# A change to a kernel

A Trainium2 kernel in raw Bass for eight cores. Each change is traced through the code before it is run; then its result is given, and at the end why.

## The reference

~~~python
import math
import jax, jax.numpy as jnp
from jax import lax
import numpy as np
D_MODEL = 1024
BATCH = 16
SEQ = 2048
DEPTH = 2
MEM_TOKENS = 256
HEAD_DIM = 64
MIX_WIDTH = D_MODEL
MLA_WIDTH = MIX_WIDTH // 2
MEM_WIDTH = MIX_WIDTH // 4
CONV_CH = MIX_WIDTH - MLA_WIDTH - MEM_WIDTH
N_MLA_HEADS = MLA_WIDTH // HEAD_DIM
N_MEM_HEADS = MEM_WIDTH // HEAD_DIM
QK_NOPE_DIM = 64
QK_ROPE_DIM = 32
QK_HEAD_DIM = QK_NOPE_DIM + QK_ROPE_DIM
V_HEAD_DIM = HEAD_DIM
Q_LORA_RANK = D_MODEL // 4
KV_LORA_RANK = D_MODEL // 8
CONV_K = 3
IN_SPLITS = (Q_LORA_RANK, KV_LORA_RANK, QK_ROPE_DIM, MEM_WIDTH, CONV_CH, CONV_CH, CONV_CH)
IN_PROJ_WIDTH = sum(IN_SPLITS)
D_FF = 2816
N_EXPERTS = 8
TOP_K = 2
EXPERT_FF = D_FF // TOP_K
N_DENSE = (DEPTH + 1) // 2
N_MOE = DEPTH // 2
Q_BLOCK = 128
ROPE_THETA = 10000.0
EPS = 1e-6
kernel_name = 'hybrid_mla_mem_shortconv_moe'
def rms_norm(x, g):
    xf = x.astype(jnp.float32)
    y = xf * lax.rsqrt(jnp.mean(xf * xf, axis=-1, keepdims=True) + EPS)
    return (y * g.astype(jnp.float32)).astype(x.dtype)
def rope_tables(seq, dtype):
    inv = 1.0 / (ROPE_THETA ** (jnp.arange(0, QK_ROPE_DIM, 2, dtype=jnp.float32) / QK_ROPE_DIM))
    ang = jnp.arange(seq, dtype=jnp.float32)[:, None] * inv[None, :]
    return jnp.cos(ang)[:, None, :].astype(dtype), jnp.sin(ang)[:, None, :].astype(dtype)
def apply_rope(x, cos, sin):
    x1, x2 = jnp.split(x, 2, axis=-1)
    return jnp.concatenate([x1 * cos - x2 * sin, x2 * cos + x1 * sin], axis=-1)
def causal_block_attention(q, k, v):
    B, S, H, Dq = q.shape
    nb = S // Q_BLOCK
    scale = 1.0 / math.sqrt(Dq)
    qb = q.reshape(B, nb, Q_BLOCK, H, Dq).transpose(1, 0, 2, 3, 4)
    kpos = jnp.arange(S)
    neg = jnp.finfo(jnp.float32).min
    def block(args):
        qi, start = args
        s = jnp.einsum('bqhd,bkhd->bhqk', qi, k).astype(jnp.float32) * scale
        qpos = start + jnp.arange(Q_BLOCK)
        s = jnp.where(kpos[None, :] <= qpos[:, None], s, neg)
        p = jax.nn.softmax(s, axis=-1).astype(v.dtype)
        return jnp.einsum('bhqk,bkhd->bqhd', p, v)
    out = lax.map(block, (qb, jnp.arange(nb) * Q_BLOCK))
    return out.transpose(1, 0, 2, 3, 4).reshape(B, S, H, v.shape[-1])
def causal_short_conv(u, w):
    C = u.shape[-1]
    return lax.conv_general_dilated(u, w[:, None, :], window_strides=(1,), padding=[(CONV_K - 1, 0)],
                                    dimension_numbers=('NWC', 'WIO', 'NWC'), feature_group_count=C)
def swiglu(h, w_gu, w_down):
    g, u = jnp.split(h @ w_gu, 2, axis=-1)
    return (jax.nn.silu(g) * u) @ w_down
def moe_swiglu(h, w_router, w_gu, w_down):
    logits = (h @ w_router).astype(jnp.float32)
    top_val, top_idx = lax.top_k(logits, TOP_K)
    top_w = jax.nn.softmax(top_val, axis=-1)
    combine = jnp.einsum('bsk,bske->bse', top_w,
                         jax.nn.one_hot(top_idx, N_EXPERTS, dtype=jnp.float32)).astype(h.dtype)
    y = jnp.zeros_like(h)
    for e in range(N_EXPERTS):
        y = y + combine[..., e:e + 1] * swiglu(h, w_gu[e], w_down[e])
    return y
def hybrid_mixer(h, mem_n, cos, sin, w_in, g_q_lat, w_q_up, g_kv_lat, w_kv_up, g_q_mla, g_k_mla,
                 w_mem_kv, g_q_mem, g_k_mem, conv_w, g_out, w_out):
    B, S, _ = h.shape
    H = N_MLA_HEADS
    z = h @ w_in
    offs = np.cumsum(IN_SPLITS)[:-1].tolist()
    q_lat, kv_lat, k_pe, q_mem, gate_b, gate_c, u = jnp.split(z, offs, axis=-1)
    q = (rms_norm(q_lat, g_q_lat) @ w_q_up).reshape(B, S, H, QK_HEAD_DIM)
    kv = (rms_norm(kv_lat, g_kv_lat) @ w_kv_up).reshape(B, S, H, QK_NOPE_DIM + V_HEAD_DIM)
    k_nope, v = kv[..., :QK_NOPE_DIM], kv[..., QK_NOPE_DIM:]
    q_nope = rms_norm(q[..., :QK_NOPE_DIM], g_q_mla[:QK_NOPE_DIM])
    q_pe = apply_rope(rms_norm(q[..., QK_NOPE_DIM:], g_q_mla[QK_NOPE_DIM:]), cos, sin)
    k_nope = rms_norm(k_nope, g_k_mla[:QK_NOPE_DIM])
    k_pe = apply_rope(rms_norm(k_pe, g_k_mla[QK_NOPE_DIM:])[:, :, None, :], cos, sin)
    qf = jnp.concatenate([q_nope, q_pe], axis=-1)
    kf = jnp.concatenate([k_nope, jnp.broadcast_to(k_pe, (B, S, H, QK_ROPE_DIM))], axis=-1)
    o_mla = causal_block_attention(qf, kf, v).reshape(B, S, MLA_WIDTH)
    km, vm = jnp.split(mem_n @ w_mem_kv, 2, axis=-1)
    M = mem_n.shape[1]
    km = rms_norm(km.reshape(B, M, N_MEM_HEADS, HEAD_DIM), g_k_mem)
    vm = vm.reshape(B, M, N_MEM_HEADS, HEAD_DIM)
    qm = rms_norm(q_mem.reshape(B, S, N_MEM_HEADS, HEAD_DIM), g_q_mem)
    s = jnp.einsum('bshd,bmhd->bhsm', qm, km).astype(jnp.float32) * (1.0 / math.sqrt(HEAD_DIM))
    p = jax.nn.softmax(s, axis=-1).astype(vm.dtype)
    o_mem = jnp.einsum('bhsm,bmhd->bshd', p, vm).reshape(B, S, MEM_WIDTH)
    o_conv = gate_b * causal_short_conv(gate_c * u, conv_w)
    a, b = MLA_WIDTH, MLA_WIDTH + MEM_WIDTH
    o = jnp.concatenate([rms_norm(o_mla, g_out[:a]), rms_norm(o_mem, g_out[a:b]),
                         rms_norm(o_conv, g_out[b:])], axis=-1)
    return o @ w_out
def setup_inputs(seed: int = 0) -> dict:
    key = jax.random.key(seed)
    ks = jax.random.split(key, 24)
    f32 = jnp.float32
    def nrm(k, shape, fan_in):
        return jax.random.normal(k, shape, f32) * (fan_in ** -0.5)
    def gain(k, shape):
        return 1.0 + 0.02 * jax.random.normal(k, shape, f32)
    L = DEPTH
    return {
        'x': jax.random.normal(ks[0], (BATCH, SEQ, D_MODEL), f32),
        'mem': jax.random.normal(ks[1], (BATCH, MEM_TOKENS, D_MODEL), f32),
        'g_mix': gain(ks[2], (L, D_MODEL)),
        'w_in': nrm(ks[3], (L, D_MODEL, IN_PROJ_WIDTH), D_MODEL),
        'g_q_lat': gain(ks[4], (L, Q_LORA_RANK)),
        'w_q_up': nrm(ks[5], (L, Q_LORA_RANK, N_MLA_HEADS * QK_HEAD_DIM), Q_LORA_RANK),
        'g_kv_lat': gain(ks[6], (L, KV_LORA_RANK)),
        'w_kv_up': nrm(ks[7], (L, KV_LORA_RANK, N_MLA_HEADS * (QK_NOPE_DIM + V_HEAD_DIM)), KV_LORA_RANK),
        'g_q_mla': gain(ks[8], (L, QK_HEAD_DIM)),
        'g_k_mla': gain(ks[9], (L, QK_HEAD_DIM)),
        'g_mem': gain(ks[10], (L, D_MODEL)),
        'w_mem_kv': nrm(ks[11], (L, D_MODEL, 2 * MEM_WIDTH), D_MODEL),
        'g_q_mem': gain(ks[12], (L, HEAD_DIM)),
        'g_k_mem': gain(ks[13], (L, HEAD_DIM)),
        'conv_w': nrm(ks[14], (L, CONV_K, CONV_CH), CONV_K),
        'g_out': gain(ks[15], (L, MIX_WIDTH)),
        'w_out': nrm(ks[16], (L, MIX_WIDTH, D_MODEL), MIX_WIDTH),
        'g_ffn': gain(ks[17], (L, D_MODEL)),
        'w_dense_gu': nrm(ks[18], (N_DENSE, D_MODEL, 2 * D_FF), D_MODEL),
        'w_dense_down': nrm(ks[19], (N_DENSE, D_FF, D_MODEL), D_FF),
        'w_router': nrm(ks[20], (N_MOE, D_MODEL, N_EXPERTS), D_MODEL),
        'w_expert_gu': nrm(ks[21], (N_MOE, N_EXPERTS, D_MODEL, 2 * EXPERT_FF), D_MODEL),
        'w_expert_down': nrm(ks[22], (N_MOE, N_EXPERTS, EXPERT_FF, D_MODEL), EXPERT_FF),
    }
def reference(x, mem, g_mix, w_in, g_q_lat, w_q_up, g_kv_lat, w_kv_up, g_q_mla, g_k_mla, g_mem,
              w_mem_kv, g_q_mem, g_k_mem, conv_w, g_out, w_out, g_ffn, w_dense_gu, w_dense_down,
              w_router, w_expert_gu, w_expert_down):
    cos, sin = rope_tables(x.shape[1], x.dtype)
    for l in range(DEPTH):
        h = rms_norm(x, g_mix[l])
        mem_n = rms_norm(mem, g_mem[l])
        x = x + hybrid_mixer(h, mem_n, cos, sin, w_in[l], g_q_lat[l], w_q_up[l], g_kv_lat[l], w_kv_up[l],
                             g_q_mla[l], g_k_mla[l], w_mem_kv[l], g_q_mem[l], g_k_mem[l], conv_w[l],
                             g_out[l], w_out[l])
        h = rms_norm(x, g_ffn[l])
        if l % 2 == 0:
            x = x + swiglu(h, w_dense_gu[l // 2], w_dense_down[l // 2])
        else:
            x = x + moe_swiglu(h, w_router[l // 2], w_expert_gu[l // 2], w_expert_down[l // 2])
    return x
~~~

## The kernel

This version passes the check below. Parts that the changes do not touch are left out, as marked.

~~~python
import math
import numpy as np
import concourse.bass as bass
import concourse.mybir as mybir
from concourse.bass_utils import run_bass_kernel_spmd
F32 = mybir.dt.float32
BF16 = mybir.dt.bfloat16
I32 = mybir.dt.int32
U32 = mybir.dt.uint32
U8 = mybir.dt.uint8
ALU = mybir.AluOpType
AF = mybir.ActivationFunctionType
AX = mybir.AxisListType
NCORES = 8
SEQ_PER_CORE = 2
S = 2048
D = 1024
KC = 8
TB = 512
NTB = S // TB
MEMT = 256
EPS = 1e-6
NH = 8
NMH = 4
EFF = 1408
NJ = EFF // 128
# ... lines 27 to 33 left out
NSL = 4
NOTK = 1
NPC = 88
NXR = 4
NTOK = SEQ_PER_CORE * S
NE = 8
EB = 256
NBLK = 2 * NTOK // EB + NE - 1
REG = NTOK // EB + 1
HROW = 1056
DUMPB = NE * REG
HSROWS = DUMPB * EB
GRPS = ((0, 3), (3, 6), (6, 9), (9, 11))
DGRPS = ((0, 6), (6, 11))
NCOLT = 1 + len(GRPS) + len(DGRPS)
SKIP = 1 << 27
class Op:
    __slots__ = ("q", "sem", "fn", "deps", "qidx", "semidx", "waits", "signal", "sigval", "clock", "inc")
class Prog:
    QUEUES = ("pe", "act", "dve", "pool", "sp")
    NDMA = 12
    def __init__(self):
        self.ops = []
        self.qops = {q: [] for q in self.QUEUES}
# ... lines 58 to 62 left out
    def add(self, q, fn, reads=(), writes=(), dma=False):
        op = Op()
        op.q = q
        op.fn = fn
        op.signal = False
        op.waits = []
        deps = set()
# ... lines 70 to 73 left out
        for k in reads:
            w = self.lastw.get(k)
            if w is not None:
                deps.add(w)
        for k in writes:
            w = self.lastw.get(k)
            if w is not None:
                deps.add(w)
            for r in self.readers.get(k, ()):
                deps.add(r)
        for k in reads:
            self.readers.setdefault(k, []).append(op)
# ... lines 86 to 88 left out
        if dma:
            rr = self.dma_rr.get(q, 0)
            op.sem = "dma_%s_%d" % (q, rr % self.NDMA)
            self.dma_rr[q] = rr + 1
            op.inc = 16
            op.signal = True
            prev = self.last_on_sem.get(op.sem)
            if prev is not None:
                deps.add(prev)
        else:
            op.sem = q
            op.inc = 1
        self.last_on_sem[op.sem] = op
        deps.discard(op)
        op.deps = deps
        op.qidx = len(self.qops[q])
        op.semidx = self.semcount.get(op.sem, 0)
        self.semcount[op.sem] = op.semidx + 1
        self.qops[q].append(op)
        self.ops.append(op)
        return op
    def fence(self, exclude=()):
        for _ in range(2):
            lasts = [o for o in self.last_on_sem.values() if o not in exclude]
            for q in self.QUEUES:
                op = self.add(q, None, (), ())
                for l in lasts:
                    if l is not op:
                        op.deps.add(l)
    def finalize(self):
        clocks = {q: {} for q in self.QUEUES}
        for op in self.ops:
            clk = clocks[op.q]
            need = {}
            for d in op.deps:
                if d.sem == op.q:
# ... lines 125 to 128 left out
                if clk.get(d.sem, -1) >= d.semidx:
                    continue
                cur = need.get(d.sem)
                if cur is None or cur.semidx < d.semidx:
                    need[d.sem] = d
            if need:
                clk = dict(clk)
                for d in need.values():
                    d.signal = True
                    for s, v in d.clock.items():
                        if clk.get(s, -1) < v:
                            clk[s] = v
                    if clk.get(d.sem, -1) < d.semidx:
                        clk[d.sem] = d.semidx
                clocks[op.q] = clk
                op.waits = list(need.values())
            op.clock = clk
        cnt = {}
        for op in self.ops:
# ... lines 148 to 158 stand in the diff
            ins = op.fn(e)
            if op.signal:
                ins.then_inc(sems[op.sem], op.inc)
class PsumPool:
    def __init__(self, n):
        self.free = list(n)
    def alloc(self):
        assert self.free, "psum exhausted"
        return self.free.pop(0)
    def release(self, b):
        self.free.append(b)
class Arena:
    BASE = 8320
    END = 229376
    def __init__(self, nc):
        self.nc = nc
        self.cur = self.BASE
        self.n = 0
        self.off = {}
    def alloc(self, name, shape, dt, at=None):
        nbytes = int(np.prod(shape[1:])) * (2 if dt == BF16 else 4)
        nbytes = (nbytes + 63) // 64 * 64
        if at is None:
            off = self.cur
            self.cur += nbytes
        else:
            off = at
        assert off + nbytes <= self.END, ("sbuf overflow", name, off, nbytes)
        self.n += 1
        self.off[name] = off
        return self.nc.alloc_sbuf_tensor_at("%s_%d" % (name, self.n), list(shape), dt, offset=off)
def build_program(cfg=None):
    cfg = cfg or {}
    nc = bass.Bass("TRN2", target_bir_lowering=False, dynamic_dma_scratch_size=8192)
    for fn, why in ((getattr(nc, "allow_low_precision", None), "bf16 matmul operands, fp32 accumulation"),
                    (getattr(nc, "allow_non_contiguous_dma", None), "weight re-layout")):
        if fn is not None:
            try:
                fn(why)
            except Exception:
                pass
    P = Prog()
    PS = PsumPool(range(3, 8))
    def din(name, shape):
        return nc.dram_tensor(name, list(shape), F32, kind="ExternalInput").ap()
    x_d = din("x", [SEQ_PER_CORE, S, D])
    mem_d = din("mem", [SEQ_PER_CORE, MEMT, D])
    win_d = din("w_in", [2, D, WIN_COLS])
    wq_d = din("w_q", [2, 256, 768])
    wkv_d = din("w_kv", [2, 128, 1024])
    wmem_d = din("w_mem_kv", [2, D, 512])
    wout_d = din("w_out", [2, D, D])
    wdgu_d = din("w_dense_gu", [1, D, 5632])
    wdd_d = din("w_dense_down", [1, 2816, D])
    wr_d = din("w_router", [1, D, 8])
    wegu_d = din("w_expert_gu_t", [NE * EFF, 2048])
    wed_d = din("w_expert_down", [NE * EFF, D])
    grep_d = din("g_rep", [2, 128, 2 * D + 64])
    gains_d = din("gains", [2, 128, NG])
    y_d = nc.dram_tensor("y", [NTOK + 128, D], F32, kind="ExternalOutput").ap()
    hs_d = nc.dram_tensor("hs_rows", [NTOK + 128, HROW], BF16).ap()
    id_d = nc.dram_tensor("slot_ids", [HSROWS, 1], I32).ap()
    id_flat = id_d.rearrange("r f -> (r f)")
    id_u8 = id_d.bitcast(U8).rearrange("r f -> (r f)")
    gub_d = nc.dram_tensor("gu_bf", [NE * EFF, 2048], BF16).ap()
    dnb_d = nc.dram_tensor("dn_bf", [NE * EFF, D], BF16).ap()
    gub_u8 = gub_d.bitcast(U8).rearrange("r f -> (r f)")
    dnb_u8 = dnb_d.bitcast(U8).rearrange("r f -> (r f)")
    rt_d = nc.dram_tensor("rope_rows", [4, 128, 16, 32], BF16).ap()
    xs_d = nc.dram_tensor("xs_rows", [NTOK, D], F32).ap()
# ... lines 229 to 231 left out
    ps = [None, None, None] + [nc.alloc_psum_tensor("psb%d" % i, [128, 512], F32) for i in range(3, 8)]
    def PK(b):
        return "ps%d" % b
    A = Arena(nc)
# ... lines 236 to 251 left out
    rpos = [A.alloc("rpos%d" % i, [128, 4], I32) for i in range(2)]
    rmask = [A.alloc("rmask%d" % i, [128, 16], BF16) for i in range(2)]
    pidx = A.alloc("pidx", [128, 8], F32)
    rid = A.alloc("rid", [128, NTOK // 128], I32)
    gains = A.alloc("gains", [128, 2, NG], F32)
    gx = A.alloc("gx", [128, 2, 2], F32)
# ... lines 258 to 294 stand in the diff
    oev = [A.alloc("oev%d" % i, [128, TB], F32) for i in range(1)]
    orc = [A.alloc("orc%d" % i, [128, 4], F32) for i in range(2)]
    otk = [A.alloc("otk%d" % i, [128, 4, 768], BF16) for i in range(NOTK)]
    h2T = [A.alloc("h2T%d" % i, [128, KC, 128], BF16) for i in range(2)]
    xT = [A.alloc("xT%d" % i, [128, 4, 128], F32, at=A.off["h2T%d" % i]) for i in range(2)]
    gBf = A.alloc("gBf", [128, D], F32)
    rtab = [A.alloc("rtab%d" % i, [128, 16, 32], BF16) for i in range(4)]
    MIX_END = A.cur
    K0 = A.off["kfT"]
    mssp = A.alloc("mssp", [128, 8], F32)
    MIX_END = A.cur
    def mem_bufs(tag, base):
        tok = A.alloc("memtok" + tag, [128, D], F32, at=base)
# ... lines 308 to 314 left out
    zrow0 = A.alloc("zrow0", [128, HROW], BF16, at=K0 + 41088)
    dmp0 = A.alloc("dmp0", [128, 2, 128, 2], I32, at=K0 + 41088 + 2112)
    itmp = [A.alloc("itmp%d" % i, [128, 16, 16], F32, at=K0 + 8192 + i * 1024) for i in range(3)]
    iint = A.alloc("iint", [128, 16, 16], I32, at=K0 + 8192 + 3 * 1024)
    costb = A.alloc("costb", [128, 16, 16], F32, at=K0 + 32768)
    sintb = A.alloc("sintb", [128, 16, 16], F32, at=K0 + 32768 + 1024)
    gpe2 = A.alloc("gpe2", [128, 2, 64], F32, at=K0 + 32768 + 2048)
    colidx = A.alloc("colidx", [128, 128], F32, at=K0 + 32768 + 2560)
    rtab1 = [A.alloc("rtab1%d" % i, [128, 16, 32], BF16, at=K0 + 36928 + i * 1024) for i in range(4)]
    pos16 = A.alloc("pos16", [128, 16], F32, at=K0 + 8192 + 4 * 1024)
# ... lines 325 to 333 stand in the diff
    ssb = [A.alloc("ssb%d" % i, [128, TB], F32) for i in range(2)]
    dw = [A.alloc("dw%d" % i, [128, NJ, 512], BF16) for i in range(NDW)]
    MB1 = mem_bufs("b", A.cur)
# ... lines 337 to 344 stand in the diff
    sse = [A.alloc("sse%d" % i, [128, EB], F32) for i in range(2)]
    ysb = [A.alloc("ysb%d" % i, [128, D], F32) for i in range(3)]
    wsel = [A.alloc("wsel%d" % i, [128, 2], F32) for i in range(2)]
    wtmp = [A.alloc("wtmp%d" % i, [128, 2, 8], F32) for i in range(2)]
    thr = A.alloc("thr", [128, 8, 16], F32)
    cge = A.alloc("cge", [128, 8, 16], F32)
    csm = A.alloc("csm", [128, 8, 8], F32)
    bi = A.alloc("bi", [128, NBLK], F32)
    bge = A.alloc("bge", [128, NBLK, 8], F32)
    ehot = A.alloc("ehot", [128, NBLK, 8], F32)
    idx = [A.alloc("idx%d" % i, [128, 2], I32) for i in range(4)]
    bsm = A.alloc("bsm", [128, 6, NBLK], F32)
# ... lines 357 to 362 stand in the diff
    def MM(out, lhsT, rhs, start, stop, r, w):
        P.add("pe", lambda e: e.matmul(out, lhsT, rhs, start=start, stop=stop), r, w)
    def TR(out, in_, r, w, idn=None):
        idn = ident[:] if idn is None else idn
        P.add("pe", lambda e: e.transpose(out, in_, idn), r, w)
    load = {"act": 0.0, "dve": 0.0, "pool": 0.0}
# ... lines 369 to 373 left out
    def ACT(out, in_, func, r, w, scale=1.0, bias=0.0, accum=None):
        cost("act", in_)
        if accum is None:
# ... lines 377 to 379 left out
    def TS(out, in0, s1, s2, op0, op1, r, w, q="dve"):
        cost(q, in0)
        if op1 is None:
            P.add(q, lambda e: e.tensor_scalar(out, in0, s1, None, op0), r, w)
        else:
            P.add(q, lambda e: e.tensor_scalar(out, in0, s1, s2, op0, op1), r, w)
# ... lines 386 to 391 left out
    def MEMSET(ap, val, w, q="dve"):
        P.add(q, lambda e: e.memset(ap, val), (), w)
    def CP(out, in_, r, w):
        cost("dve", in_)
        P.add("dve", lambda e: e.tensor_copy(out, in_), r, w)
# ... lines 397 to 399 left out
    def SCAT(out, idx, in_, r, w, add=False):
        off = bass.IndirectOffsetOnAxis(ap=idx, axis=0)
        if add:
            return P.add("pool", lambda e: e.indirect_dma_start(out=out, out_offset=off, in_=in_, in_offset=None,
                                                                compute_op=ALU.add), r, w, dma=True)
        return P.add("pool", lambda e: e.indirect_dma_start(out=out, out_offset=off, in_=in_, in_offset=None),
                     r, w, dma=True)
    nreg = [0]
    def RDMA(out, src, size, ncopy, col, r, w):
        def fn(e):
            nreg[0] += 1
            with e.register("ro%d" % nreg[0]) as rg:
                e.reg_load(rg, col)
                v = e.snap(rg, donate=True).with_bounds(min_val=0, max_val=src.shape[0] - size)
                ap = src[bass.DynSlice(v, size)].rearrange("(s p f) -> p s f", s=ncopy, p=128)
                return e.dma_start(out=out, in_=ap, bounds_check="skip_entire_dma")
        return P.add("sp", fn, r, w, dma=True)
    def DMA(q, out, in_, r, w):
        return P.add(q, lambda e: e.dma_start(out=out, in_=in_), r, w, dma=True)
# ... lines 419 to 423 left out
    def EV(out, in_, r, w, scale=None):
        if load["act"] <= load["dve"]:
            ACT(out, in_, AF.Copy, r, w, scale=1.0 if scale is None else scale)
        elif scale is None:
            CP(out, in_, r, w)
        else:
            TS(out, in_, scale, None, ALU.mult, None, r, w)
    tabops = []
    def emit_init():
# ... lines 433 to 440 left out
        P.add("pool", lambda e: e.iota(base8[:], [[REG * EB, 8]], base=0, channel_multiplier=0,
                                       allow_small_or_imprecise_dtypes=True), (), ["base8"])
        emit_mixer_weights(0)
        DMA("sp", gains[:], gains_d.rearrange("l p g -> p l g"), (), ["gains"])
        DMA("sp", wr_sb[:], wr_d[0].rearrange("(k p) e -> p k e", p=128), (), ["wr_sb"])
        TS(ident[:], colidx[:], pidx[:, 0:1], None, ALU.is_equal, None, ["colidx", "pidx"], ["ident"])
        TS(cmask[:], colidx[:], pidx[:, 0:1], -30000.0, ALU.is_lt, ALU.mult, ["colidx", "pidx"], ["cmask"])
        CP(identb[:], ident[:], ["ident"], ["identb"])
        TS(umat[:], colidx[:], pidx[:, 0:1], None, ALU.is_gt, None, ["colidx", "pidx"], ["umat"])
        MEMSET(onesb[:], 1.0, ["onesb"])
        MEMSET(macc[:], 0.0, ["macc"])
        MEMSET(epsc[:], EPS, ["epsc"])
        MEMSET(ones256[:], 1.0 / 256, ["ones256"])
        MEMSET(ones128[:], 1.0 / 128, ["ones128"])
        MEMSET(blk64[:], 0.0, ["blk64"])
        MEMSET(blk64[0:64, 0:64], 1.0 / 64, ["blk64"])
        MEMSET(blk64[64:128, 64:128], 1.0 / 64, ["blk64"])
        DMA("sp", gpe2[:], grep_d[:, :, 2 * D:2 * D + 64].rearrange("l p g -> p l g"), (), ["gpe"])
# ... lines 459 to 595 left out
    NT = SEQ_PER_CORE * NTB
# ... lines 597 to 833 left out
        for nm, fn, n in (("A", itA, 4), ("B", itB, 4), ("C", itC, 3), ("Z", itZ, 4), ("D", itD, 4), ("K", itK, 4),
                          ("Eq", itEq, 4), ("Ek", itEk, 4), ("U", itU, 2), ("V", itV, 2), ("W", itW, 2)):
# ... lines 836 to 842 left out
    def out_items(l, g):
# ... lines 844 to 939 left out
        def itR(j0):
# ... lines 941 to 984 left out
            pos = R[:, 96:112].rearrange("p (j b) -> p j b", j=2)
# ... lines 986 to 1001 left out
        for nm, fn, n in (("ON", itON, 4), ("OT", itOT, 3), ("O", itO, 4)):
# ... lines 1003 to 1051 left out
        def __init__(self, items, pre=0):
# ... lines 1053 to 1087 left out
    def groups_of(g):
# ... lines 1089 to 1091 left out
        while i < len(ch):
            cap = 1024 if len(groups) % 2 == 0 else 512
            pos = 0
            grp = []
            while i < len(ch) and pos + ch[i]["n"] <= cap and pos % 512 + ch[i]["n"] <= 512:
# ... lines 1097 to 1099 left out
                grp.append(c)
                i += 1
            groups.append((grp, pos))
# ... lines 1103 to 1105 left out
    def attention(l, g, side):
# ... lines 1107 to 1110 left out
        ng = len(groups)
# ... lines 1112 to 1115 left out
        def front(i):
# ... lines 1117 to 1121 left out
            used = set()
            for c in grp:
                h, pos, n = c["h"], c["pos"], c["n"]
                bk = sk[pos // 512]
                used.add(bk)
                if c["kind"] == "mla":
                    MM(S_[:, pos:pos + n], kfT[0:96, c["slot"], h, c["kb"] * 128:(c["kb"] + 1) * 128],
                       qT[p][0:96, h, c["q0"]:TB], True, not c["diag"],
                       [("kfT", c["slot"], c["kb"])] + [("qT", p, j) for j in range(c["q0"] // 128, 4)], [bk])
                    if c["diag"]:
                        MM(S_[:, pos:pos + 128], identb[:], cmask[:], False, True, ["identb", "cmask"], [bk])
                else:
                    cc, r0 = h // 2, (h % 2) * 64
                    MM(S_[:, pos:pos + n], kmT[s][r0:r0 + 64, cc, c["kb"] * 128:(c["kb"] + 1) * 128],
                       qmT[r0:r0 + 64, cc, :], True, True, [("kmT", s), "qmT"], [bk])
            ACT(PT[:, 0:tot], S_[:, 0:tot], AF.Exp, sorted(used), [pk])
            last_act[0] = P.ops[-1]
        def back(i):
# ... lines 1140 to 1144 left out
            for c in grp:
                hk = (c["kind"], c["h"])
                h, pos, n, q0 = c["h"], c["pos"], c["n"], c["q0"]
# ... lines 1148 to 1150 left out
                if c["kind"] == "mla":
                    MM(ps[b][0:65, q0:TB], Vaug[:, c["slot"] * 4 + c["kb"], h, :], PT[:, pos:pos + n], c["first"], c["last"],
                       [("Vaug", c["slot"], c["kb"]), "Vone", pk], [PK(b)])
                    col = h * 64
                else:
                    MM(ps[b][0:65, :], vmaug[s][:, c["kb"], h, :], PT[:, pos:pos + n], c["first"], c["last"],
                       [("vm", s), ("vm1", s), pk], [PK(b)])
                    col = 512 + h * 64
                if c["last"]:
# ... lines 1160 to 1166 left out
                    def fin(ov=ov, ok=ok, rc=rc, col=col):
# ... lines 1168 to 1175 left out
                        P.add("dve", lambda e, o=rc[:], i_=v[:, :, 64]: e.reciprocal(o, i_), [PK(bb)], [rck])
# ... lines 1177 to 1179 left out
                    deferred.append([2, fin])
# ... lines 1181 to 1187 left out
        for i in range(ng):
# ... lines 1189 to 1191 left out
            side.upto((side.n * (i + 1)) // ng)
            tick()
        for i in range(max(0, ng - LA), ng):
            back(i)
            tick()
        while deferred:
# ... lines 1198 to 1203 stand in the diff
            while True:
                n0 = len(P.ops)
                end = next(it, "END") == "END"
                memops.extend(P.ops[n0:])
                if end:
                    break
                yield
    def lasts_of(ops):
        lasts = {}
        for o in ops:
            lasts[o.sem] = o
        return list(lasts.values())
    def setup_item():
        n0 = len(P.ops)
        emit_rope_tables()
        guard[0] = lasts_of(P.ops[n0:]) + tabops
# ... lines 1220 to 1222 left out
    def vone_item():
        MEMSET(Vaug[:, :, :, 64:65], 1.0, ["Vone"], q="pool")
        P.ops[-1].deps.update(guard[0])
        return
        yield
    def emit_mixer_layer(l):
# ... lines 1229 to 1231 left out
        for g in range(NT):
            if g + 1 < NT:
                order.append(("p", g + 1))
            if g > 0:
                order.append(("o", g - 1))
        order.append(("o", NT - 1))
        for kind, g in order:
            for j in range(4):
                uses.append(xsrc(l, g, j))
        for _ in range(NXR - 1):
# ... lines 1242 to 1245 left out
        for tag, x_ in start_items[0] + start_items[1]:
            if tag == "C0" and l == 0:
                opening.append(setup_item())
            if tag == "Z0":
                opening.append(vone_item())
            if tag == "B2" and l == 0:
                opening.append(mem_l0())
            opening.append(x_)
        PS.free = [3, 4, 5, 6, 7]
        Sched(opening).drain()
        assert len(PS.free) == 5
        PS.free = [5, 6, 7]
        if l == 0:
            guard[0] = guard[0] + lasts_of(memops)
        for g in range(NT):
            if g == NTB:
                guard[0] = []
            split = g + 1 < NT and (g + 1) % NTB == 0 and NSL == NTB
            parts = arrange(l, g - 1 if g > 0 else None, g + 1 if g + 1 < NT else None, split)
            items = parts[0]
            post = [x_ for _, x_ in parts[1]] if len(parts) > 1 else []
            lo = (l * NT + g) * NPC // (2 * NT)
            hi = (l * NT + g + 1) * NPC // (2 * NT)
            for n_, i in enumerate(range(lo, hi)):
                def pc(i=i):
                    emit_precast(i)
                    yield
# ... lines 1273 to 1284 stand in the diff
        P.add("pool", lambda e: e.iota(bi[:], [[1, NBLK]], base=0, channel_multiplier=0,
                                       allow_small_or_imprecise_dtypes=True), (), ["bi"])
        K = ["csm"]
        bC = PS.alloc()
        MM(ps[bC][:, 0:8], onesb[:], macc[:], True, True, ["onesb", "macc"], [PK(bC)])
        CP(csm[:, 0, :], ps[bC][:, 0:8], [PK(bC)], K)
# ... lines 1291 to 1294 left out
        for i, sh in enumerate((1, 2, 4)):
            dst = 2 + i
            CP(csm[:, dst, 0:sh], csm[:, src, 0:sh], K, K)
# ... lines 1298 to 1301 left out
        TT(bge[:], bi[:].unsqueeze(2).to_broadcast([128, NBLK, 8]),
           csm[:, 4, :].unsqueeze(1).to_broadcast([128, NBLK, 8]), ALU.is_ge, K + ["bi"], ["bge"])
        B = ["bsm"]
        RSUM(bsm[:, 0, :], bge[:], ["bge"], B)
        TT(ehot[:], iota8[:].unsqueeze(1).to_broadcast([128, NBLK, 8]),
           bsm[:, 0, :].unsqueeze(2).to_broadcast([128, NBLK, 8]), ALU.is_equal, B + ["iota8"], ["ehot"])
        TT(bge[:], ehot[:], csm[:, 6, :].unsqueeze(1).to_broadcast([128, NBLK, 8]), ALU.mult, K + ["ehot"], ["bge"])
        RSUM(bsm[:, 1, :], bge[:], ["bge"], B)
        TT(bsm[:, 2, :], bsm[:, 1, :], bi[:], ALU.add, B + ["bi"], B)
        TS(bsm[:, 3, :], bsm[:, 0, :], 7.5, None, ALU.is_gt, None, B, B)
# ... lines 1312 to 1318 stand in the diff
        STT(bsm[:, 2, :], bsm[:, 5, :], float(EFF * 2048), bsm[:, 4, :], ALU.mult, ALU.add, B, B)
        for i, (a, b_) in enumerate(GRPS):
            TS(tabf[:, :, 1 + i], bsm[:, 1, :], float(a * 128 * 4096), None, ALU.add, None, B, ["tabf"])
        for i, (a, b_) in enumerate(DGRPS):
            TS(tabf[:, :, 1 + len(GRPS) + i], bsm[:, 2, :], float(a * 128 * 2048), None, ALU.add, None, B, ["tabf"])
        CP(tabi[:], tabf[:], ["tabf"], ["tabi"])
    def emit_experts():
        IDS = [("ids", g, c) for g in range(NTOK // 128) for c in range(2)] + ["idfill"]
        HRW = [("hrow", g) for g in range(NTOK // 128 + 1)]
        GUB = [("gub", i_) for i_ in range(NPC)]
        DNB = [("dnb", i_) for i_ in range(NPC)]
        outs = []
        Y0 = [("y0", g) for g in range(NTOK // 128)]
        def load(b):
            w2 = b % 2
            for i, (a, b_) in enumerate(GRPS):
                RDMA(GU[w2][:, a:b_, :].bitcast(U8), gub_u8, (b_ - a) * 128 * 4096, b_ - a, tabi[0:1, b, 1 + i:2 + i],
                     ["tabi"] + GUB, [("GU", w2, i)])
            for i, (a, b_) in enumerate(DGRPS):
                c = 1 + len(GRPS) + i
                RDMA(DN[w2][:, a:b_, :].bitcast(U8), dnb_u8, (b_ - a) * 128 * 2048, b_ - a, tabi[0:1, b, c:c + 1],
                     ["tabi"] + DNB, [("DN", w2, i)])
        def loadh(b):
            h3, i4 = b % 3, b % 4
            def fn(e):
                nreg[0] += 1
                with e.register("ro%d" % nreg[0]) as rg:
                    e.reg_load(rg, tab0[0:1, b:b + 1])
                    v = e.snap(rg, donate=True).with_bounds(min_val=0, max_val=(HSROWS - EB) * 4)
                    return e.dma_start(out=idx[i4][:].bitcast(U8),
                                       in_=id_u8[bass.DynSlice(v, EB * 4)].rearrange("(p s) -> p s", p=128))
            P.add("act", fn, ["tab0"] + IDS, [("idx", i4)], dma=True)
            for s_ in range(2):
                off = bass.IndirectOffsetOnAxis(ap=idx[i4][:, s_:s_ + 1], axis=0)
                P.add("pool", lambda e, s_=s_, off=off: e.indirect_dma_start(out=hb[h3][:, s_, :].bitcast(U32), out_offset=None, in_=hs_d.bitcast(U32),
                                                                             in_offset=off),
                      [("idx", i4)] + HRW, [("hb", h3, s_)], dma=True)
        def transp(b):
            h3, p2 = b % 3, b % 2
            for q in range(2):
                bT = PS.alloc()
                pv = ps[bT][:].bitcast(BF16)
                for ki in range(4):
                    k = q * 4 + ki
                    for s_ in range(2):
                        o = ki * EB + s_ * 128
                        P.add("pe", lambda e, o=pv[:, o:o + 128], i=hb[h3][:, s_, k * 128:(k + 1) * 128]:
                              e.transpose(o, i, identb[:]), [("hb", h3, s_), "identb"], [PK(bT)])
                TT(hTe[p2][:, q * 4:(q + 1) * 4, :], pv.rearrange("p (k t) -> p k t", k=4),
                   gains[:, 1, G_FFN + q * 4:G_FFN + (q + 1) * 4].unsqueeze(2).to_broadcast([128, 4, EB]), ALU.mult,
                   [PK(bT), "gains"], [("hTe", p2, q)])
                PS.release(bT)
            TT(wtmp[p2][:], hb[h3][:, :, D:D + 16].bitcast(F32),
# ... lines 1372 to 1376 left out
        load(0)
        load(1)
        transp(0)
        yi = 0
        for b in range(NBLK):
# ... lines 1382 to 1387 stand in the diff
                for half in range(2):
                    for k in range(KC):
                        MM(ps[bg][:, half * EB:(half + 1) * EB], GU[p2][:, j, k * 256 + half * 128:k * 256 + half * 128 + 128],
                           hTe[p2][:, k, :], k == 0, k == KC - 1, [("GU", p2, gi), ("hTe", p2, k // 4)], [PK(bg)])
                si = j % 2
                ACT(sse[si][:], ps[bg][:, 0:EB], AF.Silu, [PK(bg)], [("sse", si)])
                TT(Ae[p2][:, j, :], sse[si][:], ps[bg][:, EB:2 * EB], ALU.mult, [("sse", si), PK(bg)], [("Ae", p2, j)])
                PS.release(bg)
            if b + 1 < NBLK:
                transp(b + 1)
            for s_ in range(2):
                y3 = yi % 3
                yi += 1
                for half in range(2):
                    bO = PS.alloc()
                    for j in range(NJ):
                        gi = next(i for i, (a, b_) in enumerate(DGRPS) if a <= j < b_)
                        MM(ps[bO][:], Ae[p2][:, j, s_ * 128:(s_ + 1) * 128], DN[p2][:, j, half * 512:(half + 1) * 512],
                           j == 0, j == NJ - 1, [("Ae", p2, j), ("DN", p2, gi)], [PK(bO)])
                    dst = ysb[y3][:, half * 512:(half + 1) * 512]
                    if half == 0:
                        ACT(dst, ps[bO][:], AF.Copy, [PK(bO), ("wsel", p2)], [("ysb", y3)], scale=wsel[p2][:, s_:s_ + 1])
                    else:
                        TS(dst, ps[bO][:], wsel[p2][:, s_:s_ + 1], None, ALU.mult, None, [PK(bO), ("wsel", p2)],
                           [("ysb", y3)])
# ... lines 1413 to 1423 stand in the diff
        wgu = wdgu_d[0]
        ui, j = (i // NJ) % 2, i % NJ
        gc0, uc0 = ui * EFF, 2816 + ui * EFF
        sl = i % NGU
        for o, c0 in ((0, gc0), (128, uc0)):
# ... lines 1429 to 1435 stand in the diff
            deps.update(P.readers.get(k, ()))
        n0 = len(P.ops)
        load_gu(0)
        load_gu(1)
        load_ht(0, 0)
        load_ht(0, 1)
        for o in P.ops[n0:]:
            o.deps.update(deps)
    gun = [2]
    def emit_ffn(s, prefetch_l=None, side=None):
# ... lines 1446 to 1448 left out
        for ui in range(2):
            gc0, uc0, dr0 = ui * EFF, 2816 + ui * EFF, ui * EFF
            for j in range(NJ):
                i = (s * 2 + ui) * NJ + j
                sl = i % NGU
# ... lines 1454 to 1456 left out
                if ui == 0 and 2 <= j < 10:
                    for b in range(2 * (j - 2), 2 * (j - 2) + 2):
                        row = s * S + b * 128
                        op = DMA("sp", XF[:, b, :], xs_d[row:row + 128, :], [("xs", row // 128)], [("XF", b, 0), ("XF", b, 1)])
                        op.deps.add(P.qops["act"][-1])
                if side is not None:
                    next(side, None)
                if j == NJ - 3:
                    for half in range(2):
                        DMA("pool", dw[half][:], wd[dr0:dr0 + EFF, half * 512:(half + 1) * 512]
                            .rearrange("(j p) n -> p j n", p=128), (), [("dw", half)])
                for t in range(NTB):
                    if t == 2 and side is not None:
                        next(side, None)
# ... lines 1471 to 1480 stand in the diff
                    PS.release(bg)
                    TT(ABUF[:, j, t * TB:(t + 1) * TB], ssb[si][:], ps[bu][:], ALU.mult, [("ssb", si), PK(bu)],
                       [("A", j, t)])
                    PS.release(bu)
            if prefetch_l is not None and ui == 1:
                emit_mixer_weights(prefetch_l, prefetch=True)
            for half in range(2):
                hs = slice(half * 512, (half + 1) * 512)
                for b in range(16):
                    bo = PS.alloc()
                    for j in range(NJ):
                        MM(ps[bo][:], ABUF[:, j, b * 128:(b + 1) * 128], dw[half][:, j, :], j == 0, j == NJ - 1,
# ... lines 1493 to 1495 left out
                    if ui == 1 and half == 1:
                        row = s * S + b * 128
                        DMA("sp", xs_d[row:row + 128, :], XF[:, b, :], [("XF", b, 0), ("XF", b, 1)], [("xs", row // 128)])
# ... lines 1499 to 1510 left out
    P.fence()
    PS.free = [5, 6, 7]
    for k in range(KC):
        TS(wrg[:, k, :], wr_sb[:, k, :], gcol(1, G_FFN + k), None, ALU.mult, None, ["wr_sb", "gains"], ["wrg"])
# ... lines 1515 to 1519 left out
    for o in out_dmas:
        fin.deps.add(o)
    P.finalize()
    sem_names = list(P.semcount.keys())
    import contextlib
    with contextlib.ExitStack() as st:
        sems = {nm: st.enter_context(nc.semaphore("s_" + nm)) for nm in sem_names}
# ... lines 1527 to 1533 stand in the diff
        @block.vector
        def _(e):
            P.replay("dve", e, sems)
        @block.gpsimd
        def _(e):
            P.replay("pool", e, sems)
        @block.sync
        def _(e):
            P.replay("sp", e, sems)
    return nc, P
def prep_weights(inp):
    f = lambda a: np.ascontiguousarray(np.asarray(a, dtype=np.float32))
    wq = f(inp["w_q_up"]).reshape(2, 256, NH, 96)
    w_q = np.concatenate([wq[..., 0:64].reshape(2, 256, 512), wq[..., 64:96].reshape(2, 256, 256)], axis=2)
    wkv = f(inp["w_kv_up"]).reshape(2, 128, NH, 128)
    w_kv = np.concatenate([wkv[..., 0:64].reshape(2, 128, 512), wkv[..., 64:128].reshape(2, 128, 512)], axis=2)
    G = np.zeros((2, 128, NG), np.float32)
    R = np.zeros((2, 128, 2 * D + 64), np.float32)
    for l in range(2):
# ... lines 1553 to 1569 left out
        R[l, :, 0:D] = np.asarray(inp["g_mix"][l], np.float32)[None, :]
        R[l, :, D:2 * D] = np.asarray(inp["g_ffn"][l], np.float32)[None, :]
        R[l, :, 2 * D:2 * D + 32] = gq[None, 64:96]
        R[l, :, 2 * D + 32:2 * D + 64] = gk[None, 64:96]
    wr = f(inp["w_router"])
    return {
        "w_in": f(inp["w_in"]),
        "w_q": np.ascontiguousarray(w_q),
        "w_kv": np.ascontiguousarray(w_kv),
        "w_mem_kv": f(inp["w_mem_kv"]),
        "w_out": f(inp["w_out"]),
# ... lines 1581 to 1583 left out
        "w_expert_gu_t": np.ascontiguousarray(
            f(inp["w_expert_gu"])[0].reshape(NE, KC, 128, 2, NJ, 128).transpose(0, 4, 2, 1, 3, 5).reshape(NE * EFF, 2048)),
        "w_expert_down": f(inp["w_expert_down"])[0].reshape(NE * EFF, D),
# ... lines 1587 to 1590 left out
def kernel(**inputs):
# ... lines 1592 to 1598 left out
    for c in range(NCORES):
# ... lines 1600 to 1602 left out
        in_maps.append(m)
    res = run_bass_kernel_spmd(nc, in_maps, core_ids=list(range(NCORES)))
    out = np.concatenate([np.asarray(r["y"], np.float32)[:NTOK].reshape(SEQ_PER_CORE, S, D) for r in res.results], axis=0)
    return out
~~~

## The check

Each version is built for the chip and then run in the instruction-level simulator with its race detector on. The run must end, and the outputs must be finite and agree with the reference within bounds. A version can fail by a data race, a semaphore race, a deadlock, NaN or inf, wrong values, a read of memory that it has not written, or a refusal by the build. The simulator fills memory that was never written with NaN and refuses most reads of bytes that still belong to an earlier tile. The race detector takes semaphore waits and drains, with what follows from them, as order. Queue order serves between TensorE's matmuls and transposes, except in the row-tile case below; on another engine it does not order a compute instruction's write after an earlier compute instruction's read, whatever the distance. It also counts as data races, when nothing orders them, two engines on one PSUM bank and 32-partition quadrant, reads included; two matmuls from different row tiles of one tiling mode into one bank and quadrant; and two Pool instructions in which different Q7 cores both read or both write the same 16 partitions, the cores being counted from each operand's start partition. A wait on an engine's compute instruction covers its earlier compute instructions. Most reads of SBUF or PSUM bytes last written under another tensor's name are refused, padding included.

## Change 1, to the kernel above

~~~diff
--- before.py
+++ after.py
@@ -148,11 +148,11 @@
             if op.signal:
                 cnt[op.sem] = cnt.get(op.sem, 0) + op.inc
                 op.sigval = cnt[op.sem]
-    def replay(self, q, e, sems):
-        for op in self.qops[q]:
+    def replay(self, q, e, sems, a=0, b=None, idle=False):
+        for op in self.qops[q][a:b]:
             for d in op.waits:
                 e.wait_ge(sems[d.sem], d.sigval)
-            if op.fn is None:
+            if op.fn is None or idle:
                 if op.signal:
                     e.nop(nofuse=True).then_inc(sems[op.sem], op.inc)
                 continue
@@ -258,37 +258,40 @@
     kmT = [A.alloc("kmT%d" % i, [128, 2, MEMT], BF16) for i in range(2)]
     vmaug = [A.alloc("vmaug%d" % i, [128, 2, NMH, 65], BF16) for i in range(2)]
     PERS_END = A.cur
+    w_out = A.alloc("w_out", [128, KC, D], BF16)
+    DEAD0 = A.cur
     w_in = A.alloc("w_in", [128, KC, WIN_COLS], BF16)
     w_q = A.alloc("w_q", [128, 2, 768], BF16)
     w_kv = A.alloc("w_kv", [128, 1024], BF16)
-    w_out = A.alloc("w_out", [128, KC, D], BF16)
     MW_END = A.cur
-    kfT = A.alloc("kfT", [96, NSL, NH, TB], BF16)
-    Vaug = A.alloc("Vaug", [128, NSL * 4, NH, 65], BF16)
-    qT = [A.alloc("qT%d" % i, [96, NH, TB], BF16) for i in range(2)]
-    qmT = A.alloc("qmT", [128, 2, TB], BF16)
     hT = A.alloc("hT", [128, KC, TB], BF16)
-    oT = A.alloc("oT", [128, 6, TB], BF16)
-    xr = [A.alloc("xr%d" % i, [128, D], F32) for i in range(NXR)]
-    hr = [A.alloc("hr%d" % i, [128, HROW], BF16) for i in range(3)]
+    qT = [A.alloc("qT0", [96, NH, TB], BF16)]
     qlT = A.alloc("qlT", [128, 2, TB], BF16)
     kvT = A.alloc("kvT", [128, TB], BF16)
     sql = A.alloc("sql", [128, 3, TB], BF16)
-    sqr = [A.alloc("sqr%d" % i, [128, TB], BF16) for i in range(3)]
     qmt = [A.alloc("qmt%d" % i, [128, 256], BF16) for i in range(4)]
     qtk = [A.alloc("qtk%d" % i, [128, NH, 96], BF16) for i in range(2)]
     ktk = [A.alloc("ktk%d" % i, [128, NH, 96], BF16) for i in range(2)]
     qpe = [A.alloc("qpe%d" % i, [128, NH, 32], F32) for i in range(2)]
     rb = A.alloc("rb", [128, NH, 32], F32)
+    cu = A.alloc("cu", [128, TB], F32)
+    vb = A.alloc("vb", [128, TB + 4], F32)
+    cy = A.alloc("cy", [128, 2, TB], F32)
+    DEAD1 = A.cur
+    kfT = A.alloc("kfT", [96, NSL, NH, TB], BF16)
+    Vaug = A.alloc("Vaug", [128, NSL * 4, NH, 65], BF16)
+    qT.append(A.alloc("qT1", [96, NH, TB], BF16))
+    qmT = A.alloc("qmT", [128, 2, TB], BF16)
+    oT = A.alloc("oT", [128, 6, TB], BF16)
+    xr = [A.alloc("xr%d" % i, [128, D], F32) for i in range(NXR)]
+    hr = [A.alloc("hr%d" % i, [128, HROW], BF16) for i in range(3)]
+    sqr = [A.alloc("sqr%d" % i, [128, TB], BF16) for i in range(3)]
     kpe = A.alloc("kpe", [128, 4, 32], F32)
     kb_ = A.alloc("kb", [128, 32], F32)
     st = [A.alloc("st%d" % i, [128, 32], F32) for i in range(8)]
     acz = [A.alloc("acz%d" % i, [128, 16], F32) for i in range(2)]
     lst = [A.alloc("lst%d" % i, [128, 4, 8], F32) for i in range(2)]
-    cu = A.alloc("cu", [128, TB], F32)
-    vb = A.alloc("vb", [128, TB + 4], F32)
     vcar = A.alloc("vcar", [128, 2, 2], F32)
-    cy = A.alloc("cy", [128, 2, TB], F32)
     ocn = [A.alloc("ocn%d" % i, [128, 2, TB], BF16) for i in range(2)]
     PTA = [A.alloc("PTA%d" % i, [128, 2 * TB], BF16) for i in range(2)]
     PTB = [A.alloc("PTB%d" % i, [128, TB], BF16) for i in range(2)]
@@ -325,9 +328,11 @@
     inv16 = A.alloc("inv16", [128, 16], F32, at=K0 + 8192 + 4 * 1024 + 64)
     A.cur = PERS_END
     NGU, NDW = 4, 2
-    gu = [A.alloc("gu%d" % i, [128, KC, 256], BF16) for i in range(2)]
+    gu23 = [A.alloc("gu%d" % i, [128, KC, 256], BF16) for i in (2, 3)]
     HT = A.alloc("HT", [128, 16, KC, 128], BF16)
-    gu += [A.alloc("gu%d" % i, [128, KC, 256], BF16) for i in range(2, NGU)]
+    assert A.off["HT"] + 8192 >= DEAD0
+    gu = [A.alloc("gu%d" % i, [128, KC, 256], BF16) for i in (0, 1)] + gu23
+    HP = (4, 8, 12, 0)
     assert A.cur >= MW_END, "prefetched mixer weights must lie inside HT+gu"
     XF = A.alloc("XF", [128, 16, D], F32)
     ABUF = A.alloc("ABUF", [128, NJ, S], BF16)
@@ -337,8 +342,13 @@
     FFN_END = A.cur + 16448
     assert FFN_END <= Arena.END
     A.cur = PERS_END
-    GU = [A.alloc("GU%d" % i, [128, NJ, 2048], BF16) for i in range(2)]
-    DN = [A.alloc("DN%d" % i, [128, NJ, D], BF16) for i in range(2)]
+    A.cur = DEAD0
+    GU = [A.alloc("GU0", [128, NJ, 2048], BF16)]
+    DN = [A.alloc("DN0", [128, NJ, D], BF16)]
+    assert A.cur <= DEAD1
+    A.cur = DEAD1
+    GU.append(A.alloc("GU1", [128, NJ, 2048], BF16))
+    DN.append(A.alloc("DN1", [128, NJ, D], BF16))
     hb = [A.alloc("hb%d" % i, [128, 2, HROW], BF16) for i in range(3)]
     hTe = [A.alloc("hTe%d" % i, [128, KC, EB], BF16) for i in range(2)]
     Ae = [A.alloc("Ae%d" % i, [128, NJ, EB], BF16) for i in range(2)]
@@ -357,6 +367,7 @@
     tabf = A.alloc("tabf", [128, NBLK, NCOLT], F32)
     tabi = A.alloc("tabi", [128, NBLK, NCOLT], I32)
     tab0 = A.alloc("tab0", [128, NBLK], I32)
+    tabu = A.alloc("tabu", [128, NBLK], I32)
     MOE_END = A.cur
     if cfg.get("verbose"):
         print("SBUF: pers_end", PERS_END, "mix_end", MIX_END, "ffn_end", FFN_END, "moe_end", MOE_END, "limit", Arena.END)
@@ -1198,6 +1209,10 @@
             tick()
         side.drain()
     memops = []
+    pre_ops = []
+    preg = [None]
+    skips = {}
+    SURE = 2 * NTOK // EB
     def mem_l0():
         for s_ in range(SEQ_PER_CORE):
             it = mem_path(s_, 0, MB0)
@@ -1273,12 +1288,32 @@
                 items.insert(len(items) * (n_ + 1) // (hi - lo + 1) + n_, ("pc", pc()))
             if l == 0 and g == NT - 1:
                 ffn_preload()
+            if l == 1 and g == NT - 1:
+                deps = [o for o in lasts_of(P.ops) if not o.sem.startswith("dma_")]
+                n_ = len(items)
+                for i in range(len(GRPS) + len(DGRPS)):
+                    def pl(i=i):
+                        w_preload(i, deps)
+                        yield
+                    items.insert(n_ * (i + 3) // 10 + i, ("pl", pl()))
             pre = 1 + max([i for i, (tag, _) in enumerate(items) if tag == "OT2"], default=-1)
             attention(l, g, Sched([x_ for _, x_ in items], pre))
             if post:
                 Sched(post).drain()
         Sched([x_ for _, x_ in arrange(l, NT - 1, None)[0]]).drain()
-        P.fence()
+        P.fence(exclude=set(pre_ops))
+    def w_preload(i, deps):
+        ng = len(GRPS)
+        if i < ng:
+            a, b_ = GRPS[i]
+            op = DMA("act", GU[0][:, a:b_, :], gub_d[a * 128:b_ * 128, :].rearrange("(s p) f -> p s f", p=128),
+                     [("gub", i_) for i_ in range(a, b_)], [("GU", 0, i)])
+        else:
+            a, b_ = DGRPS[i - ng]
+            op = DMA("act", DN[0][:, a:b_, :], dnb_d[a * 128:b_ * 128, :].rearrange("(s p) f -> p s f", p=128),
+                     [("dnb", i_) for i_ in range(a, b_)], [("DN", 0, i - ng)])
+        op.deps.update(deps)
+        pre_ops.append(op)
     def emit_tables():
         P.add("pool", lambda e: e.iota(thr[:], [[0, 8], [EB, 16]], base=0, channel_multiplier=0,
                                        allow_small_or_imprecise_dtypes=True), (), ["thr"])
@@ -1312,7 +1347,9 @@
         TT(bsm[:, 5, :], bsm[:, 0, :], bsm[:, 3, :], ALU.subtract, B, B)
         TS(tabf[:, :, 0], bsm[:, 2, :], float(EB * 4), None, ALU.mult, None, B, ["tabf"])
         CP(tab0[:], tabf[:, :, 0], ["tabf"], ["tab0"])
-        MEMSET(bsm[:, 4, 0:2], 0.0, B)
+        CP(tabu[:], bsm[:, 3, :], B, ["tabu"])
+        MEMSET(bsm[:, 4, 1:2], 0.0, B)
+        TS(bsm[:, 4, 0:1], bsm[:, 5, 0:1], 0.5, None, ALU.is_lt, None, B, B)
         TT(bsm[:, 4, 2:NBLK], bsm[:, 5, 2:NBLK], bsm[:, 5, 0:NBLK - 2], ALU.is_equal, B, B)
         TS(bsm[:, 4, :], bsm[:, 4, :], float(SKIP), None, ALU.mult, None, B, B)
         STT(bsm[:, 1, :], bsm[:, 5, :], float(EFF * 4096), bsm[:, 4, :], ALU.mult, ALU.add, B, B)
@@ -1382,6 +1419,10 @@
             p2, i4 = b % 2, b % 4
             if b + 2 < NBLK:
                 loadh(b + 2)
+            q0 = None
+            if b >= SURE:
+                P.add("pe", lambda e, b=b: e.reg_load(preg[0], tabu[0:1, b:b + 1]), ["tabu"], ())
+                q0 = len(P.qops["pe"])
             for j in range(NJ):
                 gi = next(i for i, (a, b_) in enumerate(GRPS) if a <= j < b_)
                 bg = PS.alloc()
@@ -1413,11 +1454,13 @@
                     PS.release(bO)
                 outs.append(SCAT(y_d, idx[i4][:, s_:s_ + 1], ysb[y3][:], [("idx", i4), ("ysb", y3)] + Y0, ["y"],
                                  add=True))
+            if q0 is not None:
+                skips[q0] = len(P.qops["pe"])
             if b + 2 < NBLK:
                 load(b + 2)
         return outs
     def load_ht(s, t, ex=()):
-        DMA("act", HT[:, 4 * t:4 * t + 4].rearrange("p b k t -> p b (k t)"),
+        DMA("act", HT[:, HP[t]:HP[t] + 4].rearrange("p b k t -> p b (k t)"),
             h2_d[s, 4 * t:4 * t + 4].rearrange("b p k t -> p b (k t)"),
             [("h2", s, b) for b in range(4 * t, 4 * t + 4)], [("HT", t)] + list(ex))
     def load_gu(i, ex=()):
@@ -1429,7 +1472,7 @@
             DMA("pool", gu[sl][:, :, o:o + 128],
                 wgu[:, c0 + j * 128: c0 + (j + 1) * 128].rearrange("(k p) n -> p k n", p=128), (), [("gu", sl)] + list(ex))
     def ffn_preload():
-        MW = ["w_q", "w_kv", "w_in"] + [("w_in", k) for k in range(KC)]
+        MW = ["w_q", "w_kv", "w_in"] + [("w_in", k) for k in range(KC)] + [("hT", j) for j in range(4)]
         deps = set()
         for k in MW:
             deps.add(P.lastw[k])
@@ -1471,10 +1514,10 @@
                     bg = PS.alloc()
                     bu = PS.alloc()
                     for k in range(KC):
-                        MM(ps[bg][:], gu[sl][:, k, 0:128], HT[:, 4 * t:4 * t + 4, k, :], k == 0, k == KC - 1,
+                        MM(ps[bg][:], gu[sl][:, k, 0:128], HT[:, HP[t]:HP[t] + 4, k, :], k == 0, k == KC - 1,
                            [("gu", sl), ("HT", t)], [PK(bg)])
                     for k in range(KC):
-                        MM(ps[bu][:], gu[sl][:, k, 128:256], HT[:, 4 * t:4 * t + 4, k, :], k == 0, k == KC - 1,
+                        MM(ps[bu][:], gu[sl][:, k, 128:256], HT[:, HP[t]:HP[t] + 4, k, :], k == 0, k == KC - 1,
                            [("gu", sl), ("HT", t)], [PK(bu)])
                     si = (j * NTB + t) % 2
                     ACT(ssb[si][:], ps[bg][:], AF.Silu, [PK(bg)], [("ssb", si)])
@@ -1527,7 +1570,18 @@
         block = st.enter_context(nc.Block())
         @block.tensor
         def _(e):
-            P.replay("pe", e, sems)
+            with e.register("unused") as rg:
+                preg[0] = rg
+                pos = 0
+                for q0 in sorted(skips):
+                    P.replay("pe", e, sems, pos, q0)
+                    pos = skips[q0]
+                    with e.If_eq(rg, 0):
+                        P.replay("pe", e, sems, q0, pos)
+                    with e.Else():
+                        e.wait_ge(sems["pe"], max(o.sigval for o in P.qops["pe"][:q0] if o.signal))
+                        P.replay("pe", e, sems, q0, pos, idle=True)
+                P.replay("pe", e, sems, pos, None)
         @block.scalar
         def _(e):
             P.replay("act", e, sems)
~~~

### Trace

1. Hunks in order.
 - `replay` gains a range and `idle`.
 - SBUF: `w_out` moves before DEAD0. `hT`, `qT0`, `qlT`..`cy` move before DEAD1, and `kfT` onward follows.
 - FFN: gu2/gu3 come first, then HT, then gu0/gu1, with `HP=(4,8,12,0)`.
 - MoE: GU0/DN0 lie in DEAD0..DEAD1, GU1/DN1 after. `tabu` is new.
 - Mixer, l=1, last g: six act-queue DMAs fill GU0/DN0, and the fence excludes them.
 - `emit_tables`: block 0 becomes skippable.
 - Experts: `reg_load` and skip ranges from b=32.
 - `load_ht` and the gate/up matmuls use HP. `ffn_preload` adds the `hT` keys.
 - The PE block gains If/Else.

2. Does the dead zone hold GU0 and DN0? `w_in` at 1440 columns (from the reference's splits) is 23040 bytes, `w_q` 3072, `w_kv` 2048: 28160. Then hT 8192, qT0 8192, qlT 2048, kvT 1024, sql 3072, qmt 2048, qtk 3072, ktk 3072, qpe 2048, rb 1024, cu 2048, vb 2112, cy 4096: 42048. DEAD1 = DEAD0+70208. GU0 is 11*2048*2 = 45056 and DN0 22528, together 67584, so the assert holds.

3. MoE total. PERS_END+16384+70208+67584 = +154176. Adding hb 12672, hTe 8192, Ae 11264, sse 2048, ysb 12288 gives 200640. The tables with NBLK=39 bring about 208830. The limit 229376 needs PERS_END ≤ about 20540. The base is 8320; the printed persistent buffers are small (kmT 2048, vmaug 2176). The full total cannot be formed, but it looks roomy. The mixer total is a permutation of the old one.

4. Do K0-relative buffers now hit something live? Those printed end at K0+41088+2112+2048 = K0+45248. `kfT` plus `Vaug` span 32768+16640 = 49408, still contiguous. The base of MB0 is left out.

5. FFN layout: gu2/gu3 at PERS+0..8192, HT +8192..40960, gu0/gu1 +40960..49152. The assert on HT+8192 gives PERS+16384 = DEAD0, equal, so it holds; 49152 ≥ 44544 holds too. `load_ht` and the matmuls both index `HP[t]`, so t=0 uses blocks 4-7 and t=3 blocks 0-3. The four quarters are distinct.

6. Does the FFN preload touch live bytes? HT t=0 and t=1 cover DEAD0+0..16384, inside `w_in`. gu0 covers DEAD0+24576..28672: w_q, w_kv and 512 bytes of hT. gu1 covers 28672..32768: hT. At g=NT-1 no `("p", g+1)` remains, so these are dead, and MW now names the hT keys, whose writers and readers enter `deps`. `w_out`, still needed by the O items, lies under gu2/gu3 and HT t=3, which are not preloaded. The lines writing `("hT", j)` are left out; the key form cannot be confirmed.

7. Prefetch of mixer weights stands after all gate/up matmuls of ui=1; its key list is left out.

8. MoE preload. At g=7 attention reads `qT[1]`, which is beyond DEAD1; `qT[0]` was last read at g=6. `deps` takes the last op of every compute semaphore at the start of g=7, after all projections. A wait on an engine's compute instruction covers its earlier compute instructions. DMAs are omitted, but those that filled `w_in` were waited for by PE readers. Side items for g-1 use ocn, otk, oT, xr, hr, all outside the zone as far as printed. Same-queue act dependencies go through left-out lines 125 to 128.

9. Preload contents: rows a*128..b*128 of `gub_d` with `"(s p) f -> p s f"` match the RDMA layout for expert 0. Keys `("gub", a..b-1)` match 128-row units, 88 in all. Both sides are bf16, so HWDGE needs no cast.

10. Is a fence that skips six DMAs safe? An excluded op may hide an earlier DMA on its semaphore. `deps.add(prev)` made the act queue wait for that one, and other queues wait for act's fence op, so it is covered. The pre-ops themselves are lastw of `("GU",0,i)`, so `load(0)`'s RDMA waits for them even when its transfer is skipped; PE then waits for the RDMA.

11. Skip value for block 0: `bsm[5,0] < 0.5` gives 1 when its expert is 0, then times SKIP. If expert 0 has no tokens, it loads. Block 1 gets 0 and always loads. Block 2 onward compares with b-2, the same slot. Row 4 is rewritten whole before use.

12. PE skip. Used blocks fill a prefix, since `tabu` is `bsm0 > 7.5`. Blocks 32..38 are tested. A skipped b also skips `transp(b+1)`, and b+1 is then unused as well. At b=31 the range is unconditional, so block 32 gets its transposes.

13. Semaphores in the Else. Every signalled op becomes a nop with its waits and the same increment, so counts agree. The Trainium skill's page "PSUM — Partial Sum Buffer" warns that a nop's increment can fire while a matmul is in flight. The Else opens with `e.wait_ge(sems["pe"], max(...))` over all signalled earlier ops, which closes that for those waited on. Later nops follow no PE datapath work, and PE never resumes computing after an idle range.

14. What do other engines read in idle blocks? ACT reads stale PSUM already written: finite fp32, or pairs of bf16 transposes seen as fp32, also of moderate size. DVE's `TT(hTe..., pv...)` reads the bank as bf16, and stale fp32 matmul output has arbitrary low halves, some with an all-ones exponent. Thus hTe may hold NaN or inf. Who reads it? Only PE gate/up matmuls of an idle block, which are nops. No NaN reaches `Ae` or `ysb`, since those come from fp32 PSUM views. Whether an intermediate NaN alone counts is open; this is the sharpest risk.

15. `reg_load` from `tabu[0:1, b:b+1]` has the form already used on sp and act; it waits on `tabu`, written by DVE as I32. Its result feeds `e.If_eq(rg, 0)`. Builder behaviour for If_eq/Else cannot be read from the lines.

16. Weighing: no certain fault in layout, dependencies or counts. The riskiest new access is DVE and ACT reading stale PSUM in idle blocks; what reaches `hTe` and `Ae` is kept out of the result because every PE consumer is idle under `idle=True`. Next is the GU0 preload over mixer buffers, closed by `op.deps.update(deps)`. The forecast is a pass, with a remaining chance of a NaN report on `hTe`.

Verdict before the run: it passes the check (chance of passing: 68 in 100).

### Result

The version produced NaN or inf.

~~~text
NonfiniteError: psb6 has 67 nan elements, 0.051116943359375%
~~~

## Trying a fix

Step 14 found this: `TT(hTe...)` reads psb6 through `pv`, and 67 of 128*1024 bf16 elements are the message's 0.0511 percent. The skip range that sets it off includes `transp(b + 1)`. A repair must execute those transposes and idle only the matmuls around them.

~~~diff
--- before.py
+++ after.py
@@ -1435,6 +1435,10 @@
                 TT(Ae[p2][:, j, :], sse[si][:], ps[bg][:, EB:2 * EB], ALU.mult, [("sse", si), PK(bg)], [("Ae", p2, j)])
                 PS.release(bg)
+            if q0 is not None:
+                skips[q0] = len(P.qops["pe"])
             if b + 1 < NBLK:
                 transp(b + 1)
+            if q0 is not None:
+                q0 = len(P.qops["pe"])
             for s_ in range(2):
                 y3 = yi % 3
~~~

Eight transposes fill each bank's 1024 bf16 columns before the DVE reads them, so `pv` is finite as before the change. Seen as fp32, those pairs stay finite for ACT. New risk: PE computes between idle ranges. The second Else waits for the signalled last transpose, both arms keep waits and counts, and the register still holds the flag. A second fault hidden behind the NaN, in the branch or preload, remains possible. Chance of passing: 83 in 100.

The patched version passed the check.

The run confirms that real transposes before DVE's bf16 view remove the NaN, and that the two skip ranges pass; no chip ran the patched version. The patch cures the fault that the check reports. It takes back part of the change: `transp(b + 1)` behind an unused block `b` executes again, and only the matmuls stay skipped. The try's "A repair must execute those transposes" is too strict: keeping DVE from running `TT(hTe...)` in those blocks would also remove the read, but that was not run. ACT and DVE still read stale banks as fp32 in idle blocks; those reads passed this run.

## Why change 1 failed

The rule is the check above, which lists NaN or inf as a failure apart from wrong values. Before the change PE ran every transpose, so DVE found fresh bf16 there.

On a chip the printed code shows no harm. The bad `hTe` is read only by gate/up matmuls of unused blocks, which are nops. A used block's `hTe` comes from a used predecessor or from an unconditional range. Only the checker objects.

The trace in hindsight. Step 14 found the mechanism but left "Whether an intermediate NaN alone counts is open", and step 16 kept only "a remaining chance of a NaN report on `hTe`". The report names `psb6`, the bank that DVE reads, and not `hTe`. The check lists "NaN or inf" apart from "wrong values", so containment protects the result but not the check.

The likelihood of such a NaN was not estimated either. A whole-bank bf16 view has 65536 low halves. If their bits were spread evenly, about 1 in 256 would have an all-ones exponent, so none at all would be unlikely. Whether blocks are unused could also be judged from the print: NBLK is 39, and rounding eight experts up to 256 rows seldom needs all 39.

Step 12 noticed that `transp(b+1)` is skipped too and tested only whether its data is needed, not who still reads the bank. The byte sums of steps 2, 3, 5 and 6 recount correctly.

To carry over. When one engine's work is skipped while others replay theirs, list every read of the skipped engine's outputs that still runs, and the dtype of its view. A bf16 view of stale fp32 sums can be NaN, and this check fails it even if the value is never used.
